# A change to a kernel

A Trainium2 kernel in Tile. Each change is traced through the code before it is run; then its result is given, and at the end why.

## The reference

~~~python
import math
import jax, jax.numpy as jnp
from jax import lax
import numpy as np
D_MODEL = 2048
BATCH = 1
SEQ = 1024
DEPTH = 1
D_MIX = D_MODEL
SB_HEADS = 8
SB_HEAD_DIM = 128
SB_WIDTH = SB_HEADS * SB_HEAD_DIM
DF_HEADS = 8
DF_QK_DIM = 64
DF_V_DIM = 2 * DF_QK_DIM
DF_WIDTH = DF_HEADS * DF_V_DIM
ROPE_DIM = DF_QK_DIM // 4
ROPE_THETA = 500000.0
PLE_DIM = 256
Q_BLOCK = 128
NORM_EPS = 1e-6
SUBLN_EPS = 1e-5
LAMBDA_STD = 0.1
IN_SIZES = (SB_WIDTH, SB_WIDTH, SB_WIDTH, SB_WIDTH,
            DF_HEADS * 2 * DF_QK_DIM, DF_HEADS * 2 * DF_QK_DIM,
            DF_WIDTH, DF_WIDTH)
IN_COLS = sum(IN_SIZES)
kernel_name = "hybrid_stickbreak_diffattn_ple"
def rmsnorm(x, g, eps=NORM_EPS):
    xf = x.astype(jnp.float32)
    y = xf * lax.rsqrt(jnp.mean(xf * xf, axis=-1, keepdims=True) + eps)
    return (y * g.astype(jnp.float32)).astype(x.dtype)
def partial_rope(x, pos):
    half = ROPE_DIM // 2
    inv_freq = ROPE_THETA ** (-jnp.arange(0, ROPE_DIM, 2, dtype=jnp.float32) / ROPE_DIM)
    ang = pos.astype(jnp.float32)[:, None] * inv_freq[None, :]
    cos = jnp.cos(ang)[:, None, None, :].astype(x.dtype)
    sin = jnp.sin(ang)[:, None, None, :].astype(x.dtype)
    x1 = x[..., :half]
    x2 = x[..., half:ROPE_DIM]
    rot = jnp.concatenate([x1 * cos - x2 * sin, x2 * cos + x1 * sin], axis=-1)
    return jnp.concatenate([rot, x[..., ROPE_DIM:]], axis=-1)
def stick_breaking_attention(q, k, v):
    B, S, H, Dh = q.shape
    nb = S // Q_BLOCK
    scale = Dh ** -0.5
    kpos = jnp.arange(S)
    qb = q.reshape(B, nb, Q_BLOCK, H, Dh).transpose(1, 0, 2, 3, 4)
    def block(args):
        qi, bi = args
        z = jnp.einsum('bqhd,bkhd->bhqk', qi, k).astype(jnp.float32) * scale
        qpos = bi * Q_BLOCK + jnp.arange(Q_BLOCK)
        mask = kpos[None, :] < qpos[:, None]
        log_not_beta = jnp.where(mask, -jax.nn.softplus(z), 0.0)
        later = lax.cumsum(log_not_beta, axis=3, reverse=True) - log_not_beta
        w = jnp.where(mask, jnp.exp(jax.nn.log_sigmoid(z) + later), 0.0)
        return jnp.einsum('bhqk,bkhd->bqhd', w.astype(v.dtype), v)
    out = lax.map(block, (qb, jnp.arange(nb)))
    return out.transpose(1, 0, 2, 3, 4).reshape(B, S, H, Dh)
def differential_attention(q, k, v, lam):
    B, S, H, _, dq = q.shape
    nb = S // Q_BLOCK
    scale = dq ** -0.5
    kpos = jnp.arange(S)
    qb = q.reshape(B, nb, Q_BLOCK, H, 2, dq).transpose(1, 0, 2, 3, 4, 5)
    def block(args):
        qi, bi = args
        s = jnp.einsum('bqhcd,bkhcd->bhcqk', qi, k).astype(jnp.float32) * scale
        qpos = bi * Q_BLOCK + jnp.arange(Q_BLOCK)
        mask = kpos[None, :] <= qpos[:, None]
        pr = jax.nn.softmax(jnp.where(mask, s, -jnp.inf), axis=-1)
        a = pr[:, :, 0] - lam * pr[:, :, 1]
        return jnp.einsum('bhqk,bkhd->bqhd', a.astype(v.dtype), v)
    out = lax.map(block, (qb, jnp.arange(nb)))
    return out.transpose(1, 0, 2, 3, 4).reshape(B, S, H, v.shape[-1])
def setup_inputs(seed: int = 0) -> dict:
    key = jax.random.key(seed)
    ks = jax.random.split(key, 16)
    f32 = jnp.float32
    nrm = lambda k, shape, scale: jax.random.normal(k, shape, f32) * scale
    return {
        "x": nrm(ks[0], (BATCH, SEQ, D_MODEL), 1.0),
        "p": nrm(ks[1], (DEPTH, BATCH, SEQ, PLE_DIM), 1.0),
        "norm_mix_g": 1.0 + nrm(ks[2], (DEPTH, D_MODEL), 0.02),
        "w_in": nrm(ks[3], (DEPTH, D_MODEL, IN_COLS), D_MODEL ** -0.5),
        "lambda_q1": nrm(ks[4], (DEPTH, DF_QK_DIM), LAMBDA_STD),
        "lambda_k1": nrm(ks[5], (DEPTH, DF_QK_DIM), LAMBDA_STD),
        "lambda_q2": nrm(ks[6], (DEPTH, DF_QK_DIM), LAMBDA_STD),
        "lambda_k2": nrm(ks[7], (DEPTH, DF_QK_DIM), LAMBDA_STD),
        "subln_g": 1.0 + nrm(ks[8], (DEPTH, DF_V_DIM), 0.02),
        "w_out": nrm(ks[9], (DEPTH, D_MIX, D_MODEL), D_MIX ** -0.5),
        "norm_ple_g": 1.0 + nrm(ks[10], (DEPTH, D_MODEL), 0.02),
        "w_ple_gate": nrm(ks[11], (DEPTH, D_MODEL, D_MODEL), D_MODEL ** -0.5),
        "w_ple_proj": nrm(ks[12], (DEPTH, PLE_DIM, D_MODEL), PLE_DIM ** -0.5),
        "norm_final_g": 1.0 + nrm(ks[13], (D_MODEL,), 0.02),
    }
def reference(x, p, norm_mix_g, w_in, lambda_q1, lambda_k1, lambda_q2, lambda_k2, subln_g,
              w_out, norm_ple_g, w_ple_gate, w_ple_proj, norm_final_g):
    B, S, _ = x.shape
    pos = jnp.arange(S)
    split_at = [int(v) for v in np.cumsum(IN_SIZES)[:-1]]
    h = x
    for i in range(DEPTH):
        lambda_init = 0.8 - 0.6 * math.exp(-0.3 * i)
        hn = rmsnorm(h, norm_mix_g[i])
        proj = hn @ w_in[i]
        sb_q, sb_k, sb_v, sb_g, df_q, df_k, df_v, df_g = jnp.split(proj, split_at, axis=-1)
        sb_shape = (B, S, SB_HEADS, SB_HEAD_DIM)
        sb_out = stick_breaking_attention(sb_q.reshape(sb_shape), sb_k.reshape(sb_shape),
                                          sb_v.reshape(sb_shape)).reshape(B, S, SB_WIDTH)
        qk_shape = (B, S, DF_HEADS, 2, DF_QK_DIM)
        dq = partial_rope(df_q.reshape(qk_shape), pos)
        dk = partial_rope(df_k.reshape(qk_shape), pos)
        lam = (jnp.exp(jnp.sum(lambda_q1[i] * lambda_k1[i]).astype(jnp.float32))
               - jnp.exp(jnp.sum(lambda_q2[i] * lambda_k2[i]).astype(jnp.float32))
               + lambda_init)
        df_out = differential_attention(dq, dk, df_v.reshape(B, S, DF_HEADS, DF_V_DIM), lam)
        df_out = rmsnorm(df_out, subln_g[i], SUBLN_EPS) * (1.0 - lambda_init)
        df_out = df_out.reshape(B, S, DF_WIDTH)
        mixed = jnp.concatenate([sb_out * jax.nn.silu(sb_g), df_out * jax.nn.silu(df_g)], axis=-1)
        h = h + mixed @ w_out[i]
        gate = jax.nn.sigmoid(rmsnorm(h, norm_ple_g[i]) @ w_ple_gate[i])
        h = h + gate * (p[i] @ w_ple_proj[i])
    return rmsnorm(h, norm_final_g)
_drawn_inputs = setup_inputs
def setup_inputs(seed=0):
    import zlib
    import numpy as np
    out = dict(_drawn_inputs(seed))
    spreads = {}
    factors = {'norm_mix_g': 3.93,
     'lambda_k1': 6.312,
     'lambda_q2': 6.707,
     'subln_g': 69.371,
     'norm_ple_g': 200.0,
     'norm_final_g': 21.283,
     'p': 3.172,
     'w_ple_gate': 4.517,
     'w_ple_proj': 3.175}
    for name, (base, spread) in spreads.items():
        noise = np.random.default_rng([zlib.crc32(name.encode()), seed]).standard_normal(out[name].shape)
        drawn = base * np.exp(spread * noise) if base else spread * noise
        out[name] = __import__('jax').numpy.asarray(drawn.astype(out[name].dtype))
    for name, factor in factors.items():
        out[name] = (out[name] * factor).astype(out[name].dtype)
    return out
~~~

## The kernel

This version passes the check below. Parts that the changes do not touch are left out, as marked.

~~~python
import math
from collections import deque
from contextlib import ExitStack
from functools import partial
import numpy as np
import concourse.bass as bass
import concourse.tile as tile
from concourse import mybir
from concourse import bacc as _bacc
from concourse.bass_utils import run_bass_kernel_spmd
F32 = mybir.dt.float32
F32R = mybir.dt.float32r
BF16 = mybir.dt.bfloat16
AF = mybir.ActivationFunctionType
ALU = mybir.AluOpType
AX = mybir.AxisListType
P = 128
D = 2048
S = 1024
HALF = 512
NK = D // P
H = 8
SB_SCALE = 128.0 ** -0.5
# ... lines 24 to 29 stand in the diff
TURN = 76
LAG = 15
# ... lines 32 to 37 stand in the diff
ROPE = (1.5, 5, 7, 8.5, 12, 14, 15.5), (1.5, 13, 14.5, 16, 19.5, 21.5, 23)
LAM0 = 0.8 - 0.6 * math.exp(0.0)
NEG = -1.0e30
def build(nc, tc, ap):
    with ExitStack() as ctx:
        _body(ctx, nc, tc, ap)
def _body(ctx, nc, tc, ap):
    PSUM = bass.MemoryType.PSUM
    const = ctx.enter_context(tc.tile_pool(name="const", bufs=1))
    xp = ctx.enter_context(tc.tile_pool(name="xp", bufs=1))
    wp = ctx.enter_context(tc.tile_pool(name="wp", bufs=2))
    ev = ctx.enter_context(tc.tile_pool(name="ev", bufs=1))
    pp = ctx.enter_context(tc.tile_pool(name="pp", bufs=2, space=PSUM))
    dram = ctx.enter_context(tc.tile_pool(name="dram", bufs=1, space=bass.MemoryType.DRAM))
    V, G, A, T = nc.vector, nc.gpsimd, nc.scalar, nc.tensor
# ... lines 53 to 57 left out
    lamv = ev.tile([P, 4, 64], F32, name="lamv", tag="sm", bufs=5)
# ... lines 59 to 71 left out
    def consts_late():
# ... lines 73 to 76 left out
        V.tensor_tensor(lam, lsum[:, 0:1], lsum[:, 1:2], op=ALU.subtract)
        V.tensor_scalar(lam, lam, LAM0, None, op0=ALU.add)
    lastadd, lastx, lastw, lastsig = [None], [None], [None], [None]
    def rstd_from(ms, scale, eps_t, eps, out, t):
        A.activation(out, ms, AF.Ln, bias=eps_t[:, 0:1], scale=scale)
        A.activation(out, out, AF.Exp, scale=-0.5)
        V.scalar_tensor_tensor(t, ms, eps / scale, out, op0=ALU.add, op1=ALU.mult)
        V.scalar_tensor_tensor(t, t, -0.5 * scale, out, op0=ALU.mult, op1=ALU.mult)
        V.scalar_tensor_tensor(out, t, 1.5, out, op0=ALU.add, op1=ALU.mult)
    class SumSq:
        def __init__(self, pool, tag, bufs=1, sq=("sq", 2)):
            self.sq = sq
            self.acc = pool.tile([P, HALF], F32, name="ssq", tag=tag, bufs=bufs)
            self.first = True
            self.tail = []
        def add(self, t, eng=G):
            if self.first:
                A.activation(self.acc, t, AF.Square)
                self.first = False
            else:
                s = ev.tile([P, HALF], F32, name="sq", tag=self.sq[0], bufs=self.sq[1])
                A.activation(s, t, AF.Square)
                lastadd[0] = eng.tensor_tensor(self.acc, self.acc, s, op=ALU.add)
        def add_last(self, ts):
            for t in ts:
                s = ev.tile([P, HALF], F32, name="sq", tag="sq", bufs=2)
                A.activation(s, t, AF.Square)
                self.tail.append(s)
        def rstd(self, pool, tag):
            ps = pp.tile([P, HALF], F32, name="ssps", tag="t")
            n = len(self.tail)
            T.matmul(ps, ones, self.acc, start=True, stop=n == 0)
            for i, s in enumerate(self.tail):
                T.matmul(ps, ones, s, start=False, stop=i == n - 1)
            out = pool.tile([P, HALF], F32, name="rstd", tag=tag, bufs=1)
            rstd_from(ps, 1.0 / NK, eps6, EPS, out, self.acc)
            return out
    def split_scaled(kt, src, gcol, place=None):
        place = kt if place is None else place
        h = xp.tile([P, HALF], F32R, name=f"xh{kt}", tag=f"xh{place}")
        l = xp.tile([P, HALF], F32R, name=f"xl{kt}", tag=f"xl{place}")
        if gcol is None:
            lastx[0] = A.copy(h, src)
            V.tensor_tensor(l, src, h.bitcast(F32), op=ALU.subtract)
        else:
            lastx[0] = A.activation(h, src, AF.Copy, scale=gcol)
            V.scalar_tensor_tensor(l, src, gcol, h.bitcast(F32), op0=ALU.mult, op1=ALU.subtract)
        return h, l
    def wprep(wsrc, pc, half, hd, by_halves=False, later=False):
        raw = wp.tile([P, 2, 2, 2, P], F32, name="wraw", tag="wraw", bufs=2)
        hi = wp.tile([P, 2, 2, 2, P], F32R, name="whi", tag="whi")
        lo = wp.tile([P, 2, 2, 2, P], F32R, name="wlo", tag="wlo")
        keep = wlo_d[hd, pc]
        def low(o):
            V.tensor_tensor(lo[:, o], raw[:, o], hi[:, o].bitcast(F32), op=ALU.subtract)
# ... lines 132 to 138 stand in the diff
        def part(o):
            lastw[0] = nc.sync.dma_start(raw[:, o], wsrc[pc][:, o])
            if later:
                return
            split(o)
        part(slice(0, 1 if by_halves else 2))
        if later:
            return hi, lo, partial(split, slice(0, 2))
        return hi, lo, partial(part, slice(1, 2))
    class Stream:
        def __init__(self):
            units = [(ap["w_in"][hd], half, hd) for half in (1, 0) for hd in ORDER]
            self.todo = deque((w, pc, half, hd) for w, half, hd in units for pc in range(4))
            self.ready = deque()
        def prep(self, **kw):
            hi, lo, second = wprep(*self.todo.popleft(), **kw)
            self.ready.append((hi, lo))
            return second
        def take(self):
            if not self.ready:
                self.prep()
            r = self.ready.popleft()
# ... lines 161 to 163 left out
    class Side:
        def __init__(self):
# ... lines 166 to 168 left out
            self.wlo = 3
        def add(self, steps):
            self.q = sorted(self.q + [(self.now + t, fn) for t, fn in steps], key=lambda e: e[0])
        def tick(self):
            self.now += 1
            while self.q and self.q[0][0] < self.now:
                self.q.pop(0)[1]()
        def later(self, dt, fn):
            if self.written:
                self.add([(dt - 1, fn)])
# ... lines 179 to 184 stand in the diff
        if acc is None:
            acc = [pp.tile([P, HALF], F32, name=f"acc{c}", tag="acc", bufs=2) for c in range(2)]
        for pc in range(4):
            if mid and pc in mid:
                mid[pc]()
            hi, lo = stream.take()
            for c in range(2):
                for j in range(4):
                    k2, kh = j // 2, j % 2
                    xh, xl = X[pc * 2 + k2 + 8 * kh]
                    first = pc == 0 and j == 0
                    last = pc == 3 and j == 3
                    T.matmul(acc[c], hi[:, k2, kh, c, :], xh, start=first, stop=False)
                    T.matmul(acc[c], hi[:, k2, kh, c, :], xl, start=False, stop=False)
                    T.matmul(acc[c], lo[:, k2, kh, c, :], xh, start=False, stop=last)
                    side.tick()
        return acc
    mixed_d = dram.tile([2, NK, P, HALF], F32, name="mixed_d", tag="mixed_d")
    comb_d = dram.tile([2, 4, 4, P, HALF], F32, name="comb_d", tag="comb_d")
    xcomb_d = dram.tile([4, 4, P, HALF], F32, name="xcomb_d", tag="xcomb_d")
    vgpart_d = dram.tile([NVG, P, HALF], F32, name="vgpart_d", tag="vgpart_d")
    vg_d = dram.tile([2, 2, NVG, P, HALF], F32, name="vg_d", tag="vg_d")
    h_d = dram.tile([2, NK, P, HALF], F32, name="h_d", tag="h_d")
    part_d = dram.tile([8, P, HALF], F32, name="part_d", tag="part_d")
    half_d = dram.tile([2, NK, P, HALF], F32, name="half_d", tag="half_d")
    k_d = dram.tile([2 * H, P, 2 * HALF], F32R, name="k_d", tag="k_d")
    kl_d = dram.tile([H, P, HALF], F32R, name="kl_d", tag="kl_d")
    v_d = dram.tile([2 * H, P, 2 * HALF], F32R, name="v_d", tag="v_d")
    KA = [[(H + 4 * ph + i, 4 * ph + i) for i in range(4)] for ph in range(2)]
    def mixed(half, hd, t):
        ph, second, i = hd % H // 4, hd < H, hd % 4
        S1, S2, S3, S4 = [comb_d[ph, j, i] for j in range(4)]
        if half == 1 or second:
            nc.sync.dma_start(mixed_d[half, hd], t)
        if half == 1:
            n = ev.tile([P, HALF], F32, name="neg", tag="xt", bufs=4)
# ... lines 221 to 234 left out
    def attention(at, pz, half, hd, q, qz, K, KL, VV, sg, vg, rcol):
        sb = hd < H
# ... lines 237 to 247 left out
        def scores(c, rb):
            z = pz.tile([P, S], F32, name="z", tag="z")
            rs = slice(rb * P, rb * P + P)
            for ki, k in enumerate(K):
# ... lines 252 to 329 left out
        def values():
# ... lines 331 to 338 left out
            def low():
                V.tensor_tensor(v[:, 1], vps, v[:, 0].bitcast(F32), op=ALU.subtract)
                if half == 1:
                    G.dma_start(v_d[hd], v.rearrange("p a b c -> p (a b c)"))
# ... lines 343 to 356 left out
        def parts(pr, g, tp, wh, wl):
# ... lines 358 to 365 left out
            def high():
# ... lines 367 to 369 left out
            def low():
                if g == 0:
                    V.tensor_tensor(lead[:, 1], tp[:, 0, 0:P], lead[:, 0].bitcast(F32), op=ALU.subtract)
                V.tensor_tensor(wl[:, o, :], tp[:, o, :], wh[:, o, :].bitcast(F32), op=ALU.subtract)
            side.later(1, high)
            side.later(2, low)
        def mix(pr, g):
# ... lines 377 to 420 left out
            def low():
                both, sq, sqh = sqs[0]
                sql = ev.tile([P, HALF], F32R, name="sql", tag="xt", bufs=4)
                V.tensor_tensor(sql, sq, sqh.bitcast(F32), op=ALU.subtract)
                sqs[0] = both, sq, sqh, sql
            side.later(3, squared)
            side.later(5, low)
        def norm():
# ... lines 429 to 435 left out
            def step():
# ... lines 437 to 440 left out
                mixed(half, hd, sg)
            side.later(1, roots)
            side.later(4, step)
        n0 = nb // 2
        n1 = n0 - 1
        gap = GAP[half]
        if sb:
            b = TURN + LAG - 64
            ss, t0, t1, tv = [[b - 2 + 8 * rb] for rb in range(4)], b + 15, b + (36 if half else 32), 23
        else:
            t0 = TURN - 32
            ss = [[t0 - 20 + 8 * rb + 4 * c for c in range(2)] for rb in range(4)]
            t1, tv = t0 + 17, t0 - 4
        steps = [(t, partial(weights, rb, c)) for rb, ts in enumerate(ss) for c, t in enumerate(ts)]
        steps.append((tv, values))
        for pr, t, n in ((0, t0, n0), (1, t1, n1)):
            for g in range(n):
                if g:
                    steps.append((t + gap * g, partial(mix, pr, g - 1)))
                steps.append((t + gap * g, partial(turn, pr, g)))
            steps.append((t + gap * n, partial(mix, pr, n - 1)))
        if not sb:
            steps.append((t0 - 21.5, partial(A.preload_act_table_set, LOGS)))
            steps.append((t0 + 12, partial(A.preload_act_table_set, SIGS)))
            if half == 0 and hd == ORDER[-2]:
                steps.append((t0 + 42.4, partial(A.preload_act_table_set, LOGS)))
            steps.append((t0 + 44.5, norm))
        return steps
    with tc.tile_pool(name="at", bufs=2) as at, tc.tile_pool(name="pz", bufs=2, space=PSUM) as pz:
# ... lines 470 to 473 left out
        PLACE = {
            "A11": [("x", kt) for kt in KT[0:4]],
            "A12": [("x", kt) for kt in KT[4:8]],
# ... lines 477 to 482 left out
        WRING = [("wp", "whi"), ("at", "bt"), ("wp", "wlo"), ("at", "bt"), ("wp", "whi"), ("at", "bt"), ("wp", "wlo"),
                 ("at", "st"), ("at", "cs"), ("at", "st")]
        def ftile():
            return ev.tile([P, HALF], F32, name="hc", tag="f", bufs=4)
        class Seven:
            def __init__(self, w, n):
                self.w = w
                self.units = [(ph, u) for ph in range(2) for u in range(n)]
                self.wq, self.XC, self.T = {}, {}, {}
                self.made, self.late, self.slot = [], 0, 0
# ... lines 493 to 499 stand in the diff
                    hi = xp.tile([P, HALF], F32R, name=f"c{nm}h", tag=f"xh{t}")
                    lo = xp.tile([P, HALF], F32R, name=f"c{nm}l", tag=f"xl{t}")
                    return hi, lo
                hl = at.tile([P, 2, HALF], F32R, name=f"c{nm}", tag=t, bufs=2)
                return hl[:, 0, :], hl[:, 1, :]
            def split(self, nm, i, hi, lo, gain=None, raw=None, apart=False):
                raw = lo.bitcast(F32) if raw is None else raw
                if gain is None:
                    A.copy(hi, raw)
                else:
                    A.activation(hi, raw, AF.Copy, scale=gain)
                def low():
                    if gain is None:
                        V.tensor_tensor(lo, raw, hi.bitcast(F32), op=ALU.subtract)
                    else:
                        V.scalar_tensor_tensor(lo, raw, gain, hi.bitcast(F32), op0=ALU.mult, op1=ALU.subtract)
                    self.XC[nm, i] = hi, lo
                if apart:
                    self.soon.append((self.slot + 1, low))
                else:
                    low()
            def product(self, u, ph, nm, o, start, tick=False):
                wh, wl = self.wq.pop((u, ph, nm))
# ... lines 523 to 530 left out
            def load(self, u, parts=((0, slice(0, 4 * P)), (1, slice(0, 4 * P))), between=None):
                raw = wp.tile([P, 2, 4 * P], F32, name="wraw", tag="wraw", bufs=2)
                hi = wp.tile([P, 2, 4 * P], F32R, name="wfh", tag="whi")
                lo = wp.tile([P, 2, 4 * P], F32R, name="wfl", tag="wlo")
                for i, nm in enumerate(("A11", "A12")):
                    self.wq[u, 0, nm] = hi[:, i], lo[:, i]
                def fetch(k, f):
                    self.lastw = nc.sync.dma_start(raw[:, k, f], self.w(u, 0, k)[:, 0, f])
# ... lines 539 to 542 left out
                def cast(k=slice(0, 2), f=slice(0, 4 * P)):
                    A.copy(hi[:, k, f], raw[:, k, f])
                    V.tensor_tensor(lo[:, k, f], raw[:, k, f], hi[:, k, f].bitcast(F32), op=ALU.subtract)
                return cast, fetch
            def begin(self):
                rawt = [wp.tile([P, 2, 4 * P], F32, name="wraw", tag="wraw", bufs=2) for _ in range(2)]
                self.B = {11: rawt[0][:, 0], 12: rawt[0][:, 1], 21: rawt[1][:, 0], 22: rawt[1][:, 1]}
                self.b22 = ev.tile([P, 4 * P], F32, name="b22", tag="ssq")
                self.todo = []
                for n, (ph, u) in enumerate(self.units):
                    for nm, fn in self.sources(n):
                        self.todo.append(((u, ph, nm), nm == "S4", fn, partial(self.wload, n + 2, 22) if nm == "S4" else None))
            def wload(self, n, *bs):
# ... lines 556 to 559 left out
                elif n < len(self.units):
# ... lines 561 to 566 left out
            def diff(self, nm, tag, a, b):
                t = at.tile([P, 4 * P], F32, name=nm, tag=tag)
                V.tensor_tensor(t, a, b, op=ALU.subtract)
                self.T[nm] = t
                return t
            def sources(self, n):
# ... lines 573 to 586 left out
                own = [("A11", lambda: self.B[11]), ("A12", lambda: self.B[21])] if ph else []
                return own + [("S2", t2), ("S1", lambda: self.T["T1"]), ("S3", t3), ("S4", lambda: b22_), ("A22", t4)]
            def whigh(self):
# ... lines 590 to 593 left out
                src = fn()
                pool, tag = WRING[i % len(WRING)]
                if pool == "wp":
                    t = wp.tile([P, 2, 4 * P], F32R, name="wpr", tag=tag)
                else:
                    t = at.tile([P, 2, 4 * P], F32R, name="wpr", tag=tag, bufs=BUFS.get(tag, 2))
                if minus:
                    A.activation(t[:, 0], src, AF.Copy, scale=-1.0)
                else:
                    A.copy(t[:, 0], src)
                self.made.append((src, t))
            def wlow(self):
# ... lines 606 to 610 left out
                src, t = self.made[i]
                self.made[i] = None
                if minus:
                    V.scalar_tensor_tensor(t[:, 1], src, -1.0, t[:, 0].bitcast(F32), op0=ALU.mult, op1=ALU.subtract)
                else:
                    V.tensor_tensor(t[:, 1], src, t[:, 0].bitcast(F32), op=ALU.subtract)
                self.wq[key] = t[:, 0], t[:, 1]
                if then:
                    then()
            def flush(self):
# ... lines 621 to 623 left out
                while self.soon:
                    self.slot += 1
                    self.due()
            def due(self):
                fns = [fn for n, fn in self.soon if n <= self.slot]
                self.soon = [e for e in self.soon if e[0] > self.slot]
                for fn in fns:
                    fn()
            def step(self):
                self.slot += 1
                if self.slot not in self.pause:
                    self.whigh()
                    self.wlow()
                if self.slot in self.extra:
# ... lines 638 to 643 stand in the diff
                        self.xq.remove(e)
                        e[1]()
            def prod(self, u, ph, nm, o, start):
                self.product(u, ph, nm, o, start, tick=self.ticks and bool(side.q))
                if u == 7 and self.ended:
                    for k in range(4):
                        del self.XC[nm, k]
                self.after(u, ph, nm)
                self.step()
        gv = Seven(lambda u, ph, k: ap["w_vg"][u, ph, k], NVG)
        man2 = tc.manual_schedule(engines={V.engine, A.engine})
        man2.__enter__()
        gneg = ev.tile([P, NK], F32, name="gneg", tag="zm", bufs=1)
# ... lines 657 to 661 left out
        raw1 = [at.tile([P, 2, HALF], F32, name="x1", tag=t, bufs=BUFS.get(t, 2)) for t in ("bt", "bt", "bt", "st")]
        raw2 = [at.tile([P, 2, HALF], F32, name="x2", tag=t, bufs=BUFS.get(t, 2)) for t in ("cs", "st")]
        raw2 = [[t[:, 0, :], t[:, 1, :]] for t in raw2] + [[ev.tile([P, HALF], F32, name="xt", tag="xt", bufs=4) for _ in range(2)] for _ in range(2)]
        def load1(c, i):
            nc.sync.dma_start(raw1[i][:, c, :], xsrc(1, KX[0][i][c]))
        def split1(c, i):
            nm = ("A11", "A12")[c]
            gv.split(nm, i, *gv.places(PLACE[nm][i], nm), gain=gcol(KX[0][i][c]), raw=raw1[i][:, c, :])
# ... lines 670 to 675 left out
        def combine(i):
            ka, kb = KX[0][i]
            (a2, b2), (a1, b1) = raw2[i], (raw1[i][:, 0, :], raw1[i][:, 1, :])
            def one():
                gv.split("A22", i, *gv.places(PLACE["A22"][i], "A22"), gain=gcol(kb), raw=b2)
# ... lines 681 to 683 left out
            return [one, two, lambda: V.tensor_tensor(a2, a2, a1, op=ALU.subtract),
                    lambda: V.scalar_tensor_tensor(a1, a1, gneg[:, ka:ka + 1], b2, op0=ALU.mult, op1=ALU.add),
                    lambda: V.scalar_tensor_tensor(b1, b1, gneg[:, kb:kb + 1], a1, op0=ALU.mult, op1=ALU.add)]
        def divide(nm, i):
            raw = {"S1": raw2[i][1], "S3": raw2[i][0], "S2": raw1[i][:, 0, :], "S4": raw1[i][:, 1, :]}[nm]
            gv.split(nm, i, *gv.places(PLACE[nm][i], nm), gain=gcol(KX[0][i][0]) if nm == "S3" else None, raw=raw)
# ... lines 690 to 695 left out
        cast0, fetch0 = gv.load(0, parts[:2], xloads)
        cast1, fetch1 = gv.load(1, parts1)
# ... lines 698 to 772 left out
        def visit(i):
            ka, kb = KX[1][i]
            t = {(hf, c): ev.tile([P, HALF], F32, name="xv", tag="xt", bufs=4) for hf in range(2) for c in range(2)}
# ... lines 776 to 780 left out
            def one():
# ... lines 782 to 784 left out
                V.tensor_tensor(a2, a2, a1, op=ALU.subtract)
# ... lines 786 to 793 left out
        def spare():
            if not spares:
                t = at.tile([P, 2, HALF], F32, name="spare", tag="qz")
                spares.extend([t[:, 0, :], t[:, 1, :]])
            return spares.pop(0)
        def load_x(nm, i):
            hi, lo = gv.places(PLACE[nm][i], nm)
            ka, kb = KX[1][i]
            src = {"A11": (1, ka), "A12": (1, kb), "A22": (0, kb)}.get(nm)
            if src:
                raw = spare()
                with tc.issue_after(gv.lastw.ins):
                    nc.sync.dma_start(raw, xsrc(*src))
                return partial(gv.split, nm, i, hi, lo, gcol(src[1]), raw, True)
            nc.sync.dma_start(lo.bitcast(F32), xcomb_d[("S1", "S2", "S3", "S4").index(nm), i])
            return partial(gv.split, nm, i, hi, lo, gcol(ka) if nm == "S3" else None, None, True)
        ssa = [ev.tile([P, HALF], F32, name="ssa", tag=f"rstd{hf}", bufs=1) for hf in range(2)]
        def squares(n):
            ts = []
            for j in range(4):
                t = spare()
                A.dma_start(t, xsrc(j % 2, 2 * n + j // 2))
                ts.append(t)
# ... lines 817 to 823 left out
            return partial(some_of, 0), partial(some_of, 2)
        X1 = {}
        def load_x1(i):
# ... lines 827 to 830 left out
            def fn():
                A.activation(hi, lo.bitcast(F32), AF.Copy, scale=gcol(kt))
                gv.lastx = V.scalar_tensor_tensor(lo, lo.bitcast(F32), gcol(kt), hi.bitcast(F32), op0=ALU.mult, op1=ALU.subtract)
                X1[kt] = hi, lo
            return fn
        def after(u, ph, nm):
            if u < NVG - 1:
                return
            if ph == 0:
                gv.xq.extend((gv.slot + 2, load_x(nm, i)) for i in range(4))
            elif nm in ("S2", "S4"):
# ... lines 842 to 847 stand in the diff
            nm, o_, t, hf, blk = ("A22", b, s1, 0, 0) if first else ("S4", c, u2, 1, 1)
            prod(u, ph, nm, o_, False)
            o = ftile()
            V.tensor_tensor(o, o_, t, op=ALU.add)
            vput(o, ph, hf, blk, u)
        late = deque(partial(divide, "S4", i) for i in (2, 3))
        prev = None
        for ph in range(2):
            for u in range(NVG):
                last = ph == 1 and u == NVG - 1
                early = ph == 0 and u in s1s
                s1 = s1s.pop(u) if early else ev.tile([P, HALF], F32, name="s1", tag="sq", bufs=2)
                if ph:
                    a = pp.tile([P, HALF], F32, name="pa", tag="acc", bufs=2)
                    prod(u, ph, "A11", a, True)
                    A.copy(s1, a)
                    if prev:
                        rest_of(prev, True)
                elif not early:
                    nc.sync.dma_start(s1, vgpart_d[u])
                if ph == 0 and u % 3 == 0 and u < NVG - 1:
                    b, c = [pp.tile([P, HALF], F32, name="pb", tag="acc", bufs=2) for _ in range(2)]
                else:
                    b = pz.tile([P, 2, HALF], F32, name="pbc", tag="z")[:, 0, :]
                    c = pp.tile([P, HALF], F32, name="pc", tag="t")
# ... lines 873 to 875 left out
                while late:
                    late.popleft()()
                def p2():
                    prod(u, ph, "A12", a, False)
                    o = ftile()
                    A.copy(o, a)
# ... lines 882 to 887 left out
                if ph:
                    rest_of(prev, False)
                    if last:
                        u3 = p3()
                        c = pz.tile([P, 2, HALF], F32, name="pc", tag="z")[:, 0, :]
# ... lines 893 to 906 left out
                if ph and u % 2 == 0:
                    gv.xq.extend((gv.slot + 3, fn) for fn in squares(u // 2))
                if ph and u < 8:
                    A.dma_start(h_d[1, KT[8 + u]], xsrc(1, KT[8 + u]))
                if ph == 0 and u < 4:
                    gv.xq.extend((gv.slot + 3, fn) for fn in visit(u))
                if ph == 0 and u in (4, 5, 6):
                    gv.xq.extend((gv.slot + 3, load_x(nm, i)) for i in ((0,), (1,), (2, 3))[u - 4] for nm in ("A11", "A12"))
        piece0 = stream.prep(later=True)
# ... lines 916 to 920 left out
        side.written = True
        side.add([(t, gv.xq.popleft()[1]) for t in GVT[-len(gv.xq):]])
# ... lines 923 to 950 left out
        wide.append(ev.tile([P, S], BF16, name="wide", tag="sq", bufs=2))
        G.memset(wide[0][:, P:], 0.0)
        G.dma_start(wide[0][:, 0:P], ap["masks"][:, 1, :])
        wide.append(at.tile([P, 5 * P], F32, name="wide3", tag="st"))
# ... lines 955 to 970 left out
        SUMS = "S1", "S2", "S3", "S4"
        def load_operand(ph, nm, i, eng=nc.sync):
            hi, lo = op.places(("at", "qz") if ph == 0 and nm == "A22" and i > 1 else PLACE[nm][i], nm)
            a, b = KA[ph][i]
            src = {"A11": mixed_d[1, a], "A12": mixed_d[1, b], "A22": mixed_d[0, b]}.get(nm)
            if src is None:
                src = comb_d[ph, SUMS.index(nm), i]
# ... lines 978 to 981 left out
        GPLACE = {"A11": XP[0:4] + AT[4:8], "A12": XP[4:12], "S2": AT[0:4] + AT[8:12], "S1": XP[12:16] + AT[4:8], "S4": XP[4:12],
                  "S3": XP[0:4] + AT[0:4], "A22": XP[12:16] + XP[8:12]}
        NEXT = {"A11": [("A11", 0, 4)], "S3": [("A11", 4, 3)], "S1": [("A12", 0, 4)], "A22": [("A12", 4, 3)]}
        GNEXT = {("A11", 1): [("S1", 4)], ("A12", 0): [("S4", 0)], ("A12", 1): [("S4", 4)],
                 ("S2", 1): [("S3", 4)], ("S1", 1): [("A22", 0)], ("S4", 1): [("A22", 4)]}
        ssh = {}
        def gate_operand(nm, i, eng):
            hi, lo = op.places(GPLACE[nm][i], "g" + nm)
            src = {"A11": h_d[1, i], "A12": h_d[1, i + 8], "A22": h_d[0, i + 8]}.get(nm)
            if src is None:
                src = hcomb_d[SUMS.index(nm), i]
            gain = {"A11": i, "A12": i + 8, "A22": i + 8, "S3": i}.get(nm)
            if gain is not None:
                gain = gvec[:, 1, gain:gain + 1]
            eng.dma_start(lo.bitcast(F32), src)
            return partial(op.split, "g" + nm, i, hi, lo, gain, apart=True)
        def gate_loads(nm, i0, n=4, eng=nc.sync):
            e = [(op.slot + (3 if nm in ("A11", "A12") else GLAT.get(nm, 2)), gate_operand(nm, i0 + j, eng)) for j in range(n)]
            if nm == "A11" and i0 > 3:
                xq.extendleft(reversed(e))
            else:
                xq.extend(e)
# ... lines 1004 to 1009 left out
        def row_squares(hf, o):
            t = ev.tile([P, HALF], F32, name="rsq", tag=f"rstd{place[0]}", bufs=1)
            place[0] = 1 - place[0]
            A.activation(t, o, AF.Square)
            if not kept:
                kept.append((hf, t))
                return
            h0, t0 = kept.pop()
            if h0 != hf:
                add_squares(2 * h0, t0)
                kept.append((hf, t))
                return
            def add():
                V.tensor_tensor(t, t, t0, op=ALU.add)
                add_squares(2 * hf, t)
            op.soon.append((op.slot + 1, add))
# ... lines 1026 to 1029 left out
        def put(o, ph, hf, ch):
            if ph:
                G.dma_start(h_d[hf, ch], o)
                op.soon.append((op.slot + 2, partial(row_squares, hf, o)))
            else:
                G.dma_start(h_d[hf, ch], o, accum_op=ALU.add)
        def after(u, ph, nm):
            if u == 7 and ph == 0:
                op.xq.extend((op.slot + 2, load_operand(1, nm, i)) for i in range(4))
            elif u == 7:
                op.calm = True
                for e in NEXT.get(nm, ()):
                    gate_loads(*e)
        op.after = after
        op.extra = 8, 12
        prod, product, wload, xq = op.prod, op.product, op.wload, op.xq
        def operands(nm, *at_):
            for i, (t0, t1) in enumerate(at_):
# ... lines 1048 to 1080 stand in the diff
            operands("A22", (87, 101), (88, 104), (72, 107), (103, 110))
            side.add([(86.5, begun)])
            side.add([(92.5, op.whigh), (93.5, led), (94.5, led), (92.5, led)])
        def begun():
            op.begin()
            op.wload(0, 11, 12, 22, 21)
            op.wload(1, 22)
        def led():
            op.whigh()
            op.wlow()
        cs = rope_of(1)
        side.add([(24, partial(scale_rope, 1, cs)), (26, partial(rcol_of, 1)), (28, partial(rcol_of, 0))])
        qzt = at.tile([P, 2, HALF], F32R, name="qz", tag="qz")
        G.memset(qzt.bitcast(F32), 0.0)
        for half in (1, 0):
            X = X0 if half == 0 else X1
            for hd in ORDER:
                sb = hd < H
                def f32t(nm):
                    return ev.tile([P, HALF], F32, name=nm, tag="f", bufs=4)
                vg = []
                def load_vg(vg=vg, hd=hd, half=half):
                    for i in range(2):
                        vg.append(f32t(("vf", "gf")[i]))
                        nc.sync.dma_start(vg[i], vg_d[half, i, hd])
                rstd = ssa[half]
                qk = {}
                if half == 1 and hd == ORDER[-1]:
                    def swap(pc):
                        for i, kt in enumerate((pc * 2, pc * 2 + 8, pc * 2 + 1, pc * 2 + 9)):
                            side.add([((5, 6, 13, 14)[i], load_x0(kt))])
                    side.add([(8 * pc + 7, partial(swap, pc)) for pc in range(4)])
                def store_k(hd=hd, qk=qk, half=half):
                    if half == 1:
                        G.dma_start(k_d[hd].rearrange("p (a b) -> p a b", a=2), qk[1][:, :, 0:HALF])
                        if hd >= H:
                            G.dma_start(kl_d[hd - H], qk["kl"][:, 0, :])
                sg = at.tile([P, HALF], F32, name="sg", tag="sg", bufs=3)
                def normed(i, vg=vg, rstd=rstd):
                    V.tensor_tensor(vg[i], vg[i], rstd, op=ALU.mult)
                def gate(sg=sg, vg=vg):
                    A.activation(sg, vg[1], AF.Sigmoid)
                def gated(sg=sg, vg=vg):
                    V.tensor_tensor(sg, sg, vg[1], op=ALU.mult)
                acc = [pp.tile([P, HALF], F32, name=f"acc{c}", tag="acc", bufs=2) for c in range(2)]
                if sb:
# ... lines 1127 to 1133 stand in the diff
                            V.tensor_tensor(f, acc[c], rstd, op=ALU.mult)
                        qk[c] = t
                        def low():
# ... lines 1137 to 1144 stand in the diff
                    def taken(c, acc=acc, qk=qk, store_k=store_k, cs=cs):
                        f, sw = f32t("qk"), f32t("sw")
                        if c == 0:
                            t = at.tile([P, 2, HALF], F32R, name="q", tag="q")
                            other = qk["qz"] = qzt
                        else:
                            t = at.tile([P, 2, HALF + P], F32R, name="k", tag="k")
                            other = qk["kl"] = at.tile([P, 2, HALF], F32R, name="kl", tag="st")
                        A.copy(f, acc[c])
                        qk[c] = t
                        rows = [(slice(64 * b, 64 * b + 64), slice(64 - 64 * b, 128 - 64 * b)) for b in range(2)]
                        def high():
                            for b, (r, ro) in enumerate(rows):
                                A.copy(t[r, b, :HALF], f[r])
                                if c == 0:
                                    A.copy(other[r, b, :], f[r])
                                else:
                                    A.copy(t[ro, b, :HALF], f[r])
                        def low(b):
                            r, ro = rows[b]
                            if c == 0:
                                V.tensor_tensor(t[ro, b, :], f[r], t[r, b, :].bitcast(F32), op=ALU.subtract)
                                return
                            V.tensor_tensor(other[r, 0, :], f[r], t[r, b, :HALF].bitcast(F32), op=ALU.subtract)
                            for rr in (r, ro):
                                V.tensor_tensor(t[rr, b, HALF:], f[r, 3 * P:], t[r, b, 3 * P:HALF].bitcast(F32), op=ALU.subtract)
                            if b:
                                store_k()
                        steps = [lambda: V.stream_shuffle(sw, f, SWAP),
# ... lines 1174 to 1176 left out
                                 high, partial(low, 0), partial(low, 1)]
                        side.add(zip(ROPE[c], steps))
                side.add([(28, partial(taken, 0)), (31, partial(taken, 1))])
                unit(X, acc=acc)
                q, k, qz, KL = qk[0], qk[1], qk.get("qz"), qk.get("kl")
                K = [k]
                VV = []
                if half == 0:
                    k2 = at.tile([P, 2, HALF], F32R, name="k2", tag="k2")
                    v2 = at.tile([P, 2, 4, P], F32R, name="v2", tag="v2")
                    def load_kv(k2=k2, v2=v2, KL=KL, hd=hd):
                        G.dma_start(k2.rearrange("p a b -> p (a b)"), k_d[hd])
                        if hd >= H:
                            G.dma_start(KL[:, 1, :], kl_d[hd - H])
                        G.dma_start(v2.rearrange("p a b c -> p (a b c)"), v_d[hd])
                    side.add([(9, load_kv)])
                    K.append(k2)
                    VV.append(v2)
                side.add([(t, fn) for t, fn in zip((6, 17, 18, 26, 27.5) if sb else (24, 36, 37, 57, 58.5),
                                                   (load_vg, partial(normed, 0), partial(normed, 1), gate, gated))])
                side.add(attention(at, pz, half, hd, q, qz, K, KL, VV, sg, vg, rcols[half]))
                if half == 1 and hd == ORDER[-2]:
                    cs = rope_of(0)
                    side.add([(27, partial(scale_rope, 0, cs))])
                if hd >= H:
                    for kt in (2 * (hd - H), 2 * (hd - H) + 1):
                        if half == 0 and kt in KT[8:]:
                            continue
                        with tc.issue_after(lastw[0].ins):
                            nc.sync.dma_start(h_d[1 - half, kt], xsrc(1 - half, kt))
        for u in range(0, 8, 2):
            for nm in ("A11", "A12"):
                if nm == "A11":
                    aa = []
                for i in range(2):
                    if nm == "A11":
                        aa.append(pp.tile([P, HALF], F32, name="pa", tag="acc", bufs=2))
# ... lines 1214 to 1223 left out
        op.ticks = True
# ... lines 1225 to 1228 left out
        raws = {}
# ... lines 1230 to 1233 left out
                w = wp.tile([P, 2, 4 * P], F32, name="wraw", tag="wraw", bufs=2)
# ... lines 1235 to 1240 left out
                w = wp.tile([P, 2, 4 * P], F32, name="wraw", tag="wraw", bufs=2)
# ... lines 1242 to 1246 left out
                w = wp.tile([P, 2, 4 * P], F32, name="wraw", tag="wraw", bufs=2)
# ... lines 1248 to 1255 left out
        def second_places():
            for n, (ks, b) in enumerate((ks, b) for ks in range(2) for b in (12, 11, 22, 21)):
                raws[1, ks, b] = xp.tile([P, 4 * P], F32, name="wraw3", tag=f"x{'hl'[n % 2]}{KT[n // 2]}")
# ... lines 1259 to 1360 left out
        for ph in range(2):
            for u in range(8):
# ... lines 1363 to 1366 left out
                early = ph == 0 and u in s1s
# ... lines 1368 to 1381 left out
                    c = pp.tile([P, HALF], F32, name="pc", tag="t")
# ... lines 1383 to 1410 left out
                    c = pz.tile([P, 2, HALF], F32, name="pc", tag="z")[:, 0, :]
# ... lines 1412 to 1430 left out
        for b in (12, 11, 22, 21):
            raws[0, 0, b] = ev.tile([P, 4 * P], F32, name="wraw2", tag="xt", bufs=4)
# ... lines 1433 to 1460 left out
        def load_sums(half, tags):
            r = []
            for i, (pool, tag, n) in enumerate(tags):
                r.append(pool.tile([P, HALF], F32, name="sums", tag=tag, bufs=n))
# ... lines 1465 to 1560 left out
            parts2[u] = pz.tile([P, 2, HALF], F32, name="pc", tag="z")[:, 0, :], w
# ... lines 1562 to 1605 left out
        def load_q(u):
            r = []
            for i in range(2):
                r.append(xp.tile([P, HALF], F32, name="qt", tag=f"x{'hl'[i]}{KT[4 + u % 4]}"))
# ... lines 1610 to 1698 left out
        def partly(u, nm, tq, between=None):
# ... lines 1700 to 1768 left out
        def turned(ps, k, j):
            for i, (u, c) in enumerate(BLOCKS[k]):
                src = qs[u][c] if u > 5 else hpair[u][:, c, :]
# ... lines 1772 to 1928 left out
~~~

## The check

Each version is built for the chip and then run in the instruction-level simulator with its race detector on. The run must end, and the outputs must be finite and agree with the reference within bounds. A version can fail by a data race, a semaphore race, a deadlock, NaN or inf, wrong values, a read of memory that it has not written, or a refusal by the build. The simulator fills memory that was never written with NaN and refuses most reads of bytes that still belong to an earlier tile. Tile gives a tile its slot at its first write; tiles of one tag take their slots in the order in which the code first writes them, while other ready work may be reordered; a deadlock over slots is found when the kernel is built. The race detector takes semaphore waits and drains, with what follows from them, as order. Queue order serves between TensorE's matmuls and transposes, except in the row-tile case below; on another engine it does not order a compute instruction's write after an earlier compute instruction's read, whatever the distance. It also counts as data races, when nothing orders them, two engines on one PSUM bank and 32-partition quadrant, reads included; two matmuls from different row tiles of one tiling mode into one bank and quadrant; and two Pool instructions in which different Q7 cores both read or both write the same 16 partitions, the cores being counted from each operand's start partition. A wait on an engine's compute instruction covers its earlier compute instructions. Most reads of SBUF or PSUM bytes last written under another tensor's name are refused, padding included.

## Change 1, to the kernel above

~~~diff
--- before.py
+++ after.py
@@ -24,6 +24,7 @@
 DF_SCALE = 64.0 ** -0.5
 ORDER = [hd for j in range(8) for hd in (H + j, j)]
 NVG = 2 * H
+EARLY = ORDER[-2:]
 KT = [2 * pc + k2 + 8 * kh for pc in range(4) for k2 in range(2) for kh in range(2)]
 EPS = 1e-6
 SUB_EPS = 1e-5
@@ -32,6 +33,7 @@
 GAP = 4, 6
 PRIO = 300
 GVX = (22, 27), (80, 85)
+CHORE = 36
 GVT = 1, 2, 3, 4, 5, 6, 7, 8, 14, 15, 16, 17
 GLAT = {'S4': 4, 'S1': 4, 'S2': 4}
 DF = 1, 1.5, 4, 5.5
@@ -132,7 +134,7 @@
             nc.sync.dma_start(keep[:, o].bitcast(F32), lo[:, o].bitcast(F32))
         def split(o):
             side.later(1, lambda: A.copy(hi[:, o], raw[:, o]))
-            if half == 0:
+            if half == 0 or hd in EARLY:
                 nc.sync.dma_start(lo.bitcast(F32), keep.bitcast(F32))
             else:
                 side.later(side.wlo, partial(low, o))
@@ -179,6 +181,7 @@
             else:
                 fn()
     wlo_d = dram.tile([2 * H, 4, P, 2, 2, 2, P], F32R, name="wlo_d", tag="wlo_d")
+    wout_d = dram.tile([8, 2, 2, P, HALF], F32R, name="wout_d", tag="wout_d")
     stream = Stream()
     side = Side()
     def unit(X, acc=None, mid=None):
@@ -493,7 +496,7 @@
                 self.xq = deque()
                 self.after = None
                 self.soon, self.ended, self.calm = [], {}, False
-                self.extra, self.pause, self.ticks = (), (), False
+                self.extra, self.pause, self.ticks, self.chore = (), (), False, None
             def places(self, place, nm):
                 where, t = place
                 if where == "x":
@@ -638,6 +641,8 @@
                     self.whigh()
                     self.wlow()
                 self.due()
+                if self.chore:
+                    self.chore(self.slot)
                 for _ in range(3 if len(self.xq) > 8 and not self.calm else 2):
                     e = next((e for e in self.xq if e[0] <= self.slot), None)
                     if e:
@@ -842,6 +847,33 @@
                 gv.xq.extend((gv.slot + 2, load_x1(i + (4 if nm == "S4" else 0))) for i in range(4))
         gv.after = after
         gv.extra, gv.pause = GVX
+        chores = deque()
+        for u in range(8):
+            chores.extend((ap["w_out"][u, 0, k][:, 0], wout_d[u, k, 0], wout_d[u, k, 1]) for k in range(2))
+        for hd in EARLY:
+            for pc in range(4):
+                chores.extend((ap["w_in"][hd][pc][:, o].rearrange("p a b c -> p (a b c)"), None, wlo_d[hd, pc][:, o].rearrange("p a b c -> p (a b c)")) for o in range(2))
+        work = []
+        def chore(slot):
+            if slot < CHORE or slot % 3 == 2 and not work:
+                return
+            if slot % 3 == 0 and chores:
+                src, hi_d, lo_d = chores.popleft()
+                raw = ev.tile([P, HALF], F32, name="craw", tag="xt", bufs=4)
+                nc.sync.dma_start(raw, src)
+                work.append([raw, hi_d, lo_d])
+            elif slot % 3 == 1 and work:
+                raw = work[0][0]
+                hi, lo = [ev.tile([P, HALF], F32R, name=nm, tag="xt", bufs=4) for nm in ("chi", "clo")]
+                A.copy(hi, raw)
+                V.tensor_tensor(lo, raw, hi.bitcast(F32), op=ALU.subtract)
+                work[0][0] = hi, lo
+            elif slot % 3 == 2:
+                (hi, lo), hi_d, lo_d = work.pop()
+                if hi_d is not None:
+                    nc.sync.dma_start(hi_d.bitcast(F32), hi.bitcast(F32))
+                nc.sync.dma_start(lo_d.bitcast(F32), lo.bitcast(F32))
+        gv.chore = chore
         prod = gv.prod
         def rest_of(st_, first):
             u, ph, b, c, s1, u2 = st_
@@ -1048,33 +1080,27 @@
                 def load(i=i, lag=t1 - t0):
                     side.add([(lag, load_operand(0, nm, i))])
                 side.add([(t0, load)])
-        def weights_first(u, t0, t1):
+        def weights_first(u, t0, pool, tags):
             def load():
-                raw = wp.tile([P, 2, 4 * P], F32, name="wraw", tag="wraw", bufs=2)
-                for k in range(2):
-                    nc.sync.dma_start(raw[:, k], ap["w_out"][u, 0, k][:, 0])
-                hl = []
-                def cast(k):
-                    if not hl:
-                        hl.extend(wp.tile([P, 2, 4 * P], F32R, name=f"wf{nm}", tag=f"w{nm}") for nm in ("hi", "lo"))
-                    hi, lo = hl
-                    A.copy(hi[:, k], raw[:, k])
-                    def low():
-                        V.tensor_tensor(lo[:, k], raw[:, k], hi[:, k].bitcast(F32), op=ALU.subtract)
-                        op.wq[u, 0, ("A11", "A12")[k]] = hi[:, k], lo[:, k]
-                    side.later(1, low)
-                side.add([(t1 - t0 + 1.5 * k, partial(cast, k)) for k in range(2)])
+                hl = [pool.tile([P, 2, 4 * P], F32R, name=f"wf{nm}", tag=t, bufs=2) for nm, t in zip(("hi", "lo"), tags)]
+                for i in range(2):
+                    nc.sync.dma_start(hl[i].bitcast(F32), wout_d[u, :, i].bitcast(F32).rearrange("k p n -> p k n"))
+                for k, nm in enumerate(("A11", "A12")):
+                    op.wq[u, 0, nm] = hl[0][:, k], hl[1][:, k]
             side.add([(t0, load)])
         def last_steps():
             operands("A11", (8.5, 13), (8.6, 15), (9.5, 21), (9.6, 23))
-            weights_first(0, 17.5, 24.5)
+            raws, high = ("wraw", "wraw"), ("whi", "wlo")
+            weights_first(0, 21.5, wp, raws)
             operands("A12", (17.6, 29), (17.7, 31), (18.5, 35), (18.6, 37))
-            weights_first(1, 24.6, 31)
+            weights_first(1, 25, wp, high)
             operands("S2", (28.5, 42), (23.6, 41), (29.5, 59), (29.6, 62))
-            for u in range(2, 8, 2):
-                t = 8 * u - 16
-                weights_first(u, 28.5 + t, 43.0 + t)
-                weights_first(u + 1, 36.5 + t, 47.5 + t)
+            weights_first(2, 33, wp, high)
+            weights_first(3, 45, wp, raws)
+            weights_first(4, 49, wp, high)
+            weights_first(5, 61, wp, high)
+            weights_first(6, 66, at, ("st", "st"))
+            weights_first(7, 77, wp, high)
             operands("S4", (33.5, 62), (38.5, 70), (42.5, 73), (45.5, 75))
             operands("S1", (57.5, 70), (58, 73), (58.5, 76), (75.5, 85))
             operands("S3", (76, 88), (89.5, 97), (89.6, 99), (86.5, 95))
@@ -1127,7 +1153,8 @@
                     def taken(c, acc=acc, qk=qk, rstd=rstd, store_k=store_k):
                         if c == 0:
                             t = at.tile([P, 2, HALF], F32R, name="q", tag="q")
-                            f = acc[0]
+                            f = f32t("qk")
+                            A.copy(f, acc[c])
                         else:
                             t = at.tile([P, 2, HALF + P], F32R, name="k", tag="k")
                             f = f32t("qk")
@@ -1137,8 +1164,8 @@
                             V.tensor_tensor(t[:, 1, :HALF], f, t[:, 0, :HALF].bitcast(F32), op=ALU.subtract)
                             if c:
                                 store_k()
-                        side.later(1 if c else 0.6, lambda: A.copy(t[:, 0, :HALF], f))
-                        side.later(2 if c else 1, low)
+                        side.later(1, lambda: A.copy(t[:, 0, :HALF], f))
+                        side.later(2, low)
                     if half == 0 and hd == ORDER[-1]:
                         last_steps()
                 else:
~~~

### Trace

1. The hunks, in order.
- `EARLY = ORDER[-2:]` gives heads 15 and 7. `CHORE = 36` is a slot number.
- `wprep.split`: for half 1 of EARLY heads, `lo` comes by DMA from `wlo_d` instead of by `low`.
- New DRAM tile `wout_d` [8,2,2,P,512] F32R.
- `Seven` gains `chore`, called in `step` after `due`.
- `chore` uses three tiles of `ev` tag `xt` (4 slots) per item, and writes `wout_d` and `wlo_d`.
- `weights_first` loads ready hi/lo tiles into tags `wraw`, `whi`/`wlo` or `at` `st`, at new times.
- `taken(0)` of stick-breaking heads copies `acc[0]` into a tile of tag `f` (4 slots) first.

2. Shapes of the chores. `ap["w_out"][u, 0, k][:, 0]` was loaded earlier into `raw[:, k]`, [P,512], so it fits `craw` [P,HALF]. `ap["w_in"][hd][pc][:, o]` is [P,2,2,P] with an integer `o`, and `"p a b c -> p (a b c)"` makes [P,512]. The destination `wlo_d[hd, pc][:, o]` flattens the same way. Both sides keep the order that `raw[:, o]` has in `wprep`. The residual `raw - hi` uses the same copy into F32R on the same engine, so the low part matches the high part that `wprep` makes later.

3. The slot machine by hand.
- Slot 36: 36 % 3 = 0, so item 0 is popped and its DMA issued.
- Slot 37: `A.copy(hi, raw)` and the subtraction, and `work[0][0] = hi, lo`.
- Slot 38: pop and store. Slot 39: item 1.
- There are 16 + 16 = 32 items, the last at slots 129, 130 and 131.
- From 132 on: at 0 mod 3 `chores` is empty and no other branch matches; at 1 mod 3 `work` is empty; at 2 mod 3 the guard returns.

Does the stage have that many slots? `sources` gives five products per unit in phase 0 (no `own`) and seven in phase 1: 80 + 112 = 192, and `pause` (80, 85) sits at the phase boundary, which suits a count from 0. So all items finish. `flush` advances `slot` without a chore, but what triggers it inside this range is not printed; a skipped remainder would matter only before 131.

4. Tag `xt` under the manual schedule of V and A. Could `A.copy(hi, raw)` wait for a slot that a later A or V instruction releases? `visit(i)` takes all four `xt` slots, with its work queued at `gv.slot + 3`. Visits come at the ends of units 0 to 3 of phase 0, about slots 3, 8, 13 and 18; the last one's functions drain at two a slot from 21. Chores start at 36, past that. Later loads (`load_x`, `squares`) take `spare()` in tag `qz`. Among the chores, item n takes three of four slots: item 1's `raw` takes the fourth, its `chi` takes item 0's `craw`, already read at slot 37, and its `clo` waits at most for item 0's stores, issued at slot 38, two slots earlier. No wait points forward. The bodies of `visit` and `squares` are partly left out, so this is what the printed lines show.

5. Reads of `wlo_d`. Who writes `wlo_d[15]` and `wlo_d[7]` before half 1 reads them? Items 16 to 31: two heads, four `pc`, both `o`, which is the whole [P,2,2,2,P] of each piece. `low` no longer runs for them, and half 0 reads the same bytes. They are writes through a DRAM tile, so Tile orders the read behind them. The DMA page's warning that two DMAs on a queue are not ordered is met by that dependency's semaphore wait.

6. Would the DMA into `lo` be written before the preceding piece's deferred `low` at the switch from head 6 to head 15? A piece spans eight ticks and `wlo` is 3, so the deferred write comes before the next piece if preparation runs one piece apart. The same switch already exists between halves. `take`'s tail is not printed.

7. `weights_first`, DMA shape: `wout_d[u, :, i]` is [2,P,512], rearranged to [P,2,512], equal to `hl[i]`. The chore stores `wout_d[u, k, 0]` as high and `[.., 1]` as low; `zip(("hi", "lo"), tags)` matches. All 8 × 2 × 2 blocks are written by items 0 to 15.

8. Slots of the last stage, in ticks from the start of the last unit, whose matmuls take 32. The A11/A12 pass takes four ticks a product: u0 ends at 44, u1 at 48, u2 at 60, u3 at 64, u4 at 76, u5 at 80, u6 at 92, u7 at 96.
- u0 at 21.5, both in `wraw`: the last stream piece is prepared about tick 16 and copied about 17.
- u1 at 25, `whi`/`wlo`: piece 2 ended at 24. u2 at 33: piece 3 ended at 32.
- u3 at 45, `wraw`: u0 ended at 44. u4 at 49: u1's pair. u5 at 61: u2's pair.
- u7 at 77: u4's pair, free at 76.
- `begin` at 86.5 needs both `wraw` slots; u3 ended at 64.
- The ring's first `whi` at 92.5 takes u5's slot, and its fifth entry comes after the pass.

Each load precedes its use: 32, 36, 48, 52, 64, 68, 80 and 84.

9. u6 at 66 in `st`, two tiles. `wide3` holds one of these slots and `kl` the other. Head 15's scores end near tick 52 of its schedule, which is 20 here. The last head's `weights` are at 25, 33, 41 and 49. If `wide3` serves masks there, both slots are free by 66. Its reads lie in lines left out. The ring reaches `st` at its eighth entry, after u6 ends. Tile size is 4096 bytes, equal to `kl`, so the tag does not grow.

10. The added `f` tile. With a DF unit at 0 to 32 and its SB unit at 32 to 64, the DF head's `vf` and `gf` load at 56. `taken(0)` at 60 takes the third slot until about 62, `taken(1)` at 63 the fourth until about 65, and the next `load_vg` at 70 needs two, which are free. The next ropes start at 92, after `gated` at 91.5. Four suffice. The copy carries no `rstd`, as `f = acc[0]` did, so q's value stands; scores start at 57 of that unit's schedule, long after `low` at 30. ScalarE may read PSUM and write SBUF, and `acc[0]` is let go sooner.

11. Operand rules. F32R highs now arrive by a bitcast DMA, the way the lows already do. No PSUM write is added, and the new V instruction has two SBUF inputs starting at partition 0, so the quadrant hazard does not arise.

12. Weighing. No certain fault was found. The riskiest new access is u6's pair in `st` against `wide3`, closed as far as printed by the last `weights` step at 49; next is `xt` against `visit`, closed by `slot < CHORE`. A slot deadlock is the leading alternative. The forecast is a pass.

Verdict before the run: it passes the check (chance of passing: 80 in 100).

### Result

The version passed the check.

## Why change 1 passed

A near version produced NaN or inf:

~~~text
NonfiniteError: wlo_d_86 has 131072 nan elements, 100%
~~~

From that version to this one:

~~~diff
--- before.py
+++ after.py
@@ -848,16 +848,16 @@
         gv.after = after
         gv.extra, gv.pause = GVX
-        early = deque()
+        chores = deque()
         for u in range(8):
-            early.extend((ap["w_out"][u, 0, k][:, 0], wout_d[u, k, 0], wout_d[u, k, 1]) for k in range(2))
+            chores.extend((ap["w_out"][u, 0, k][:, 0], wout_d[u, k, 0], wout_d[u, k, 1]) for k in range(2))
         for hd in EARLY:
             for pc in range(4):
-                early.extend((ap["w_in"][hd][pc][:, o].rearrange("p a b c -> p (a b c)"), None, wlo_d[hd, pc][:, o].rearrange("p a b c -> p (a b c)")) for o in range(2))
+                chores.extend((ap["w_in"][hd][pc][:, o].rearrange("p a b c -> p (a b c)"), None, wlo_d[hd, pc][:, o].rearrange("p a b c -> p (a b c)")) for o in range(2))
         work = []
         def chore(slot):
             if slot < CHORE or slot % 3 == 2 and not work:
                 return
-            if slot % 3 == 0 and early:
-                src, hi_d, lo_d = early.popleft()
+            if slot % 3 == 0 and chores:
+                src, hi_d, lo_d = chores.popleft()
                 raw = ev.tile([P, HALF], F32, name="craw", tag="xt", bufs=4)
                 nc.sync.dma_start(raw, src)
~~~

The place most easily broken is the name of the queue that `chore` reads. `chore` is a closure in `_body` and looks the name up only when called. The loop that makes the products is in the same function and runs `early = ph == 0 and u in s1s` for each unit.

The near version named the queue `early`, so that line replaced it with a boolean. In `if slot % 3 == 0 and early:` a False value skips the branch, and a True one would fail at `early.popleft()`. The build got through, so `early` was False wherever `chore` tested it. No item was taken and nothing was stored.

`if half == 0 or hd in EARLY:` still loads `lo` from `wlo_d`, and for these heads `low` no longer writes it. The message fits: one piece `wlo_d[hd, pc]` has 128 × 2 × 2 × 2 × 128 = 131072 elements, and it is NaN at 100%.

Here `chores = deque()` has a name that nothing printed rebinds. All 32 items run, and the sixteen for heads 15 and 7 fill their `wlo_d` pieces before half 1. The rule is Python's closure lookup, seen in the code; the NaN in unwritten memory is the simulator's.

On a chip. No chip run of this version is shown, and a pass in the simulator leaves that open.

The trace in hindsight. The forecast was right. Steps 3 and 5 decided it: 32 items over slots 36 to 131, of which items 16 to 31 write `wlo_d` for both heads. Recounted, the 192 slots, the 32 items and the `weights_first` times hold. Step 9 is false in its clock. `attention` is added after `unit` returns, so on the clock of step 8, which starts with the last unit, head 15's last `weights` step is at 52, not 20, and the last head's are at 57, 65, 73 and 81, not 25 to 49. If `wide3` serves masks there, the last `weights` step at 81 comes after u6's load at 66, so neither step 9 nor step 12 closes that risk. The trace took for granted that `chores` still names the queue when `chore` runs; it never compared the name with those assigned in the product loop, which is the risk that the near version met. The pass settles the doubts that rested on left-out lines: `flush` in step 3, `visit` and `squares` in step 4, the tail of `take` in step 6, and the readers of `wide3` in step 9. The copy time of about 17 in step 8 was an estimate.

To carry over. When a change adds a closure that is called later from a loop in the same Python function, look for every assignment to each name it captures, loop flags included. A work queue that is rebound to False drops its stores silently, and their readers then find unwritten memory.
